# A change to a kernel

A Trainium2 kernel in raw Bass. Each change is traced through the code before it is run; then its result is given, and at the end why.

## The inputs

From the reference program:

~~~python
D_MODEL = 1024
BATCH = 1
SEQ = 256
DEPTH = 2
HEAD_DIM = 64
N_A_LAYERS = DEPTH // 2
N_B_LAYERS = DEPTH - N_A_LAYERS
MEM_LEN = 256
MEM_HEADS = 4
MEM_W = MEM_HEADS * HEAD_DIM
CONV_W = D_MODEL - MEM_W
CONV_K = 31
NSA_HEADS = (D_MODEL - MEM_W) // HEAD_DIM
NSA_W = NSA_HEADS * HEAD_DIM
NSA_KV_GROUPS = 2
HEADS_PER_GROUP = NSA_HEADS // NSA_KV_GROUPS
CMP_L = 32
CMP_STRIDE = 16
CMP_HID = 256
SEL_L = 64
N_SEL = 16
WIN = 512
Q_BLOCK = 128
D_FF = 4 * D_MODEL
KV_W = 6 * NSA_KV_GROUPS * HEAD_DIM
A_IN_W = 2 * CONV_W + MEM_W
B_IN_W = NSA_W + MEM_W + 3 * NSA_HEADS
DEPTH_2 = 1
SB_HEADS = 8
SB_HEAD_DIM = 64
MLA_HEADS = 8
QK_NOPE_DIM = 64
QK_ROPE_DIM = 32
V_HEAD_DIM = 64
Q_LORA_RANK = 256
KV_LORA_RANK = 128
SB_WIDTH = SB_HEADS * SB_HEAD_DIM
MLA_WIDTH = MLA_HEADS * V_HEAD_DIM
D_MIX = SB_WIDTH + MLA_WIDTH
IN_COLS = 3 * SB_WIDTH + Q_LORA_RANK + KV_LORA_RANK + QK_ROPE_DIM
D_FF_2 = 2816
CONV_WIDTH = 3
PLE_DIM = 256
ROPE_THETA = 10000.0
NORM_EPS = 1e-6
def setup_inputs(seed=0):
    out = dict(first_inputs(seed))
    for name, value in second_inputs(seed + 1).items():
        if name != "x":
            out[name + "_2"] = value
    return out
def setup_inputs(seed=0):
    import zlib
    import numpy as np
    out = dict(_drawn_inputs(seed))
    spreads = {}
    factors = {'mem_norm_g': 6.416,
     'mem_q_norm_g': 8.0,
     'mem_k_norm_g': 8.0,
     'a_b_glu': 8.0,
     'a_dw_b': 4.307,
     'a_ln_b': 8.0,
     'b_gate_b': 35.692,
     'b_q_norm_g': 6.946,
     'k_norm_g': 7.826,
     'cmp_pe_k': 8.0,
     'cmp_pe_v': 3.367,
     'g_q_lat_2': 8.0,
     'g_kv_lat_2': 3.636,
     'g_grp_sb_2': 12.443,
     'g_grp_mla_2': 11.003,
     'g_post_mix_2': 2.67,
     'conv_b_2': 8.0,
     'g_post_ffn_2': 2.979,
     'g_ple_gate_2': 7.978,
     'b_ple_gate_2': 64.0,
     'g_post_ple_2': 3.126}
    for name, (base, spread) in spreads.items():
        noise = np.random.default_rng([zlib.crc32(name.encode()), seed]).standard_normal(out[name].shape)
        drawn = base * np.exp(spread * noise) if base else spread * noise
        out[name] = __import__('jax').numpy.asarray(drawn.astype(out[name].dtype))
    for name, factor in factors.items():
        out[name] = (out[name] * factor).astype(out[name].dtype)
    return out
~~~

## The kernel

This version passes the check below. Parts that the changes do not touch are left out, as marked.

~~~python
import math
from contextlib import ExitStack
import numpy as np
import concourse.bass as bass
from concourse import mybir
F32 = mybir.dt.float32
F32R = mybir.dt.float32r
BF16 = mybir.dt.bfloat16
I32 = mybir.dt.int32
ALU = mybir.AluOpType
ACT = mybir.ActivationFunctionType
X_AXIS = mybir.AxisListType.X
SEQ = 256
KD = 8
TT = SEQ // 128
# ... lines 16 to 20 left out
MLP_CHUNKS = (8, 8, 8, 8)
UP_CHUNKS = (8, 8, 6)
# ... lines 23 to 28 stand in the diff
ROUNDER = 1.5 * 2.0 ** 23
SIN_LIMIT = 3.1415925
def pi_parts(value):
    parts = []
    for bits in (8, 8):
        scale = 2.0 ** (bits - math.floor(math.log2(value)))
# ... lines 35 to 39 left out
    def add(name, rows, columns, width=256, first=0, column=0):
# ... lines 41 to 74 left out
WEIGHT_BLOCKS = weight_blocks()
NBLOCKS = len(WEIGHT_BLOCKS)
DIRECT = ("cmp_k", "cmp_v", "gates", "q_up", "kv_up", "ple")
# ... lines 78 to 90 stand in the diff
for _name, _width in CONSTS:
    CONST_AT[_name] = (NCONST, _width)
# ... lines 93 to 96 left out
        self.branch, self.tt, self.heads, self.outs = branch, tt, heads, outs
        self.group, self.first, self.last = group, first, last
        self.keys = SEQ if branch == "mem" else 128 * (tt + 1)
# ... lines 100 to 102 left out
        self.keys = 128 * (tt + 1)
        self.heads = [(g, j, branch) for g, j in members for branch in range(2)]
# ... lines 105 to 107 left out
        self.first, self.last = odd == 0, odd == 1
# ... lines 109 to 111 left out
PT_RING = 6
CMP_TRANSPOSED = 5
def group_units():
    units, bursts = [], []
# ... lines 116 to 126 left out
NSA_UNITS, NSA_BURSTS = group_units()
def attention_units(kind):
    units = []
    def group(branch, tt, runs, base):
        for n, heads in enumerate(runs):
            units.append(Unit(branch, tt, heads, [h - base for h in heads], (kind, branch, tt, base),
                              n == 0, n == len(runs) - 1))
    if kind in ("mem0", "mem1"):
# ... lines 135 to 137 left out
        units = NSA_UNITS
# ... lines 139 to 143 left out
ATTENTIONS = ("mem0", "mem1", "nsa", "mla")
UNITS = {kind: attention_units(kind) for kind in ATTENTIONS}
FIRST_UNIT = {}
_n = 0
for _kind in ATTENTIONS:
    FIRST_UNIT[_kind] = _n
    _n += len(UNITS[_kind])
STAT_COL = {}
# ... lines 152 to 154 left out
        STAT_COL[_kind, _u] = _n
        _n += len(_unit.heads)
NSTAT = _n
# ... lines 158 to 161 left out
def psum_tiles():
    out = []
    def linear(stage, n, first=0):
        out.extend((stage, t) for t in range(first, first + n) if psum_of(stage, t) == (stage, t))
    def normed(name, stage, n):
        linear(stage, 2)
        linear(f"{name}.stat", 1)
# ... lines 169 to 182 stand in the diff
                linear(f"{name}.stat", 1)
                linear(f"{name}.bc", 1)
# ... lines 185 to 197 left out
    linear("mem.bc", 1)
# ... lines 199 to 216 stand in the diff
    linear("ks.stat", 1)
# ... lines 218 to 306 left out
    for kind in ("mem0", "mem1"):
# ... lines 308 to 315 left out
WEIGHT_TILES = []
# ... lines 317 to 321 left out
WEIGHTS_OF = {tile: w for w, (_, _, tile) in enumerate(WEIGHT_TILES)}
# ... lines 323 to 338 left out
def build(nc, x_in, mem_in, p_in, pos_in, consts_in, weights_in, out):
    ctx = ExitStack()
    with ctx:
# ... lines 342 to 344 left out
        def sem(name):
            if name not in semaphores:
                semaphores[name] = ctx.enter_context(nc.semaphore(name.replace(".", "_")))
            return semaphores[name]
        def flatten(t):
            return t[:, :, :].rearrange("p a b -> p (a b)")
# ... lines 351 to 353 left out
        with nc.sbuf_tensor("value_hi", [128, 2, 4, 192], F32R) as value_hi:
            pass
        act32 = sb("act32", [128, KD, SEQ])
        act_parts = sb("act_parts", [128, 2, KD, SEQ], F32R)
        act_hi, act_lo = (act_parts[:, part, :, :] for part in range(2))
        split_hi = sb("split_hi", [128, SPLIT, 1024], F32R)
        split_lo = sb("split_lo", [128, SPLIT, 1024], F32R)
        with nc.sbuf_tensor("mlp_parts", [128, 2, KD, SEQ], F32R) as mlp_parts:
            mlp_hi, mlp_lo = (mlp_parts[:, part, :, :] for part in range(2))
        with nc.sbuf_tensor("query_stack", [128, 12, SEQ], F32R) as query_stack:
# ... lines 364 to 366 left out
        sq = sb("sq", [128, KD, SEQ])
# ... lines 368 to 373 stand in the diff
            pass
        with nc.sbuf_tensor("keep_lo", [128, 4, 384], F32R) as keep_lo:
            pass
        otok = sb("otok", [128, TT, 768])
        with nc.sbuf_tensor("decays", [128, 5, 384], F32) as decays:
# ... lines 379 to 389 left out
        unused_roots = sb("unused_roots", [128, 16])
        negmax = sb("negmax", [128, NSTAT])
        rowmax = sb("rowmax", [128, NSTAT])
        rowsum = sb("rowsum", [128, NSTAT])
        rowinv = sb("rowinv", [128, 16])
        with nc.sbuf_tensor("vbd_hi", [128, 2, 384], F32R) as vbd_hi:
            pass
        tmp = sb("tmp", [128, 2, 512])
        with nc.sbuf_tensor("cmppT_hi", [128, 4, 128], F32R) as cmppT_hi, nc.sbuf_tensor("cmppT_lo", [128, 4, 128], F32R) as cmppT_lo:
            pass
        tmp2 = sb("tmp2", [128, 2, 512])
# ... lines 401 to 403 left out
        cmpbias_b = sb("cmpbias_b", [128, 32], BF16)
        gate_tok = sb("gate_tok", [128, TT, 36])
        with nc.sbuf_tensor("hidden_parts", [128, 2, 2, KD, SEQ], F32R) as hidden_parts:
            hidden_hi, hidden_lo = (hidden_parts[:, part, :, :, :] for part in range(2))
        with nc.sbuf_tensor("pt_hi", [128, 512 * PT_RING], F32R) as pt_hi, \
                nc.sbuf_tensor("vbd_lo", [128, 2, 384], F32R) as vbd_lo, nc.sbuf_tensor("beside_vbd", [128, 256], F32), \
                nc.sbuf_tensor("pt_lo", [128, 512 * PT_RING], F32R) as pt_lo, nc.sbuf_tensor("kd_lo", [128, 1024], F32R) as kd_lo_:
            pass
        with nc.sbuf_tensor("gate_weights_hi", [128, KD * 36], F32R) as gate_weights_hi, \
                nc.sbuf_tensor("gate_weights_lo", [128, KD * 36], F32R) as gate_weights_lo:
            pass
        temps = sb("temps", [128, 4 * KD * SEQ])
        hid = temps[:, :]
# ... lines 417 to 422 stand in the diff
        cmph6 = hid[:, 2304:2304 + 384].rearrange("p (c g j n) -> p c g j n", c=2, g=2, j=6)
# ... lines 424 to 455 left out
        pT = sb("pT", [128, 2, SEQ])
        pos = sb("pos", [128, SEQ], I32)
        banks = [ctx.enter_context(nc.psum_tensor(f"bank{n}", [128, 512], F32)) for n in range(NPS)]
        obanks = [ctx.enter_context(nc.psum_tensor(f"obank{n}", [128, 512], F32)) for n in range(2)]
        def const(name, a=0, n=None):
            at, width = CONST_AT[name]
            return C[:, at + a:at + (width if n is None else a + n)]
# ... lines 463 to 499 left out
        def bank(*tile):
            return banks[TILE[tile] % NPS]
# ... lines 502 to 505 left out
        def wait_tile(eng, *tile):
            eng.wait_ge(sem("psum_ready"), TILE[tile] + 1)
        def emptied(*tile):
            return sem(f"bank_emptied{TILE[tile] % NPS}")
        def wait_emptied(eng, *tile):
            eng.wait_ge(emptied(*tile), TILE[tile] // NPS + 1)
# ... lines 512 to 519 left out
        def flat(ap):
            return ap.rearrange("p a b -> p (a b)")
        def bcast(ap, n):
            return ap.unsqueeze(2).to_broadcast([ap.shape[0], ap.shape[1], n])
        def rows(ap, n):
            return ap.unsqueeze(1).to_broadcast([ap.shape[0], n, ap.shape[1]])
# ... lines 526 to 532 left out
        def wait_inverted(eng, name):
            eng.wait_ge(sem("inverted"), inverted.index(name) + 1)
# ... lines 535 to 538 left out
        def _(sp_):
            def load(b):
# ... lines 541 to 547 stand in the diff
                    sp_.wait_ge(sem("x_in" if b == 1 else "consts_in"), 16)
                load(b)
            for t in range(0, KD, 2):
                sp_.wait_ge(sem("result"), t + 2)
                sp_.dma_start(out[:, SEQ * t:SEQ * t + 2 * SEQ], flat(x[:, t:t + 2, :])).then_inc(sem("stored"), 16)
            sp_.wait_ge(sem("stored"), 16 * (KD // 2))
        @block.tensor
        def _(pe):
            def take(*tile):
                n = TILE[tile]
                if n >= NPS:
                    pe.wait_ge(sem(f"bank_emptied{n % NPS}"), n // NPS)
                return banks[n % NPS]
# ... lines 561 to 563 left out
            def mm(dst, lhsT, rhs, start=True, stop=True):
                return nc.tensor.matmul(dst, lhsT, rhs, start=start, stop=stop)
            def ready(last):
                last.then_inc(sem("psum_ready"), 1)
# ... lines 568 to 589 left out
            def linear(stage, first, count, act, arriving=None, arrivals=KD):
                for t in range(first, first + count):
                    w, kts = split_tile(stage, t)
                    dst = take(stage, t)
                    for k in range(kts):
                        if arriving is not None and t == first and k < arrivals:
                            pe.wait_ge(sem(arriving), k + 1)
                        last = product(dst[:, 0:SEQ], [part[:, k, :] for part in w], [part[:, k, :] for part in act],
                                       k == 0, k == kts - 1)
                    ready(last)
# ... lines 600 to 616 left out
            def keep_busy(dst, n):
                for _ in range(n):
                    mm(dst[:, :], ident_b[:, :], rows(cbias_b[:, :], 4))
# ... lines 620 to 646 left out
            def head_stat(name, first=0):
                nt = HEAD_NORMS[name]
                pe.wait_ge(sem(f"{name}.squares"), 1)
                dst = take(f"{name}.stat", 0)
                for tt in range(TT):
                    for k in range(nt):
                        c = tt * 2 * nt + 2 * k
                        last = mm(dst[:, c:c + 2], sq[:, first + k, 128 * tt:128 * tt + 128], const("headsel"))
                ready(last)
# ... lines 656 to 668 left out
            def transpose(dst, src):
                k = src.shape[0]
                return nc.tensor.transpose(dst, src, const("ident")[0:k, 0:k])
# ... lines 672 to 691 left out
            def probs_transposed(kind, u, n):
                slot = (FIRST_UNIT[kind] + n) % 2
                wait_emptied(pe, kind, "S", n)
                dst = take(kind, "T", n)
                for i in range(len(u.heads) * u.keys // 128):
                    last = transpose(dst[:, 128 * i:128 * i + 128], probs[:, slot, 128 * i:128 * i + 128])
                ready(last)
            def outputs(kind, u, n):
# ... lines 700 to 705 left out
                for i, h in enumerate(u.heads):
                    for k in range(nk):
# ... lines 708 to 712 left out
                        c = 128 * (i * nk + k)
# ... lines 714 to 729 stand in the diff
                    for k in range(count):
# ... lines 731 to 733 left out
            def group_scores(n):
# ... lines 735 to 737 left out
                width = 2 * u.keys
                for i, (g, j) in enumerate(u.members):
                    both = dst[:, width * i:width * i + width].rearrange("p (b k) -> p b k", b=2)
                    for part in (kd_hi, kd_lo):
                        mm(both, query_stack[:, 6 * g + j, tok], part[:, :, g, 0:u.keys], part is kd_hi, False)
                    last = mm(both[:, :, 128 * u.tt:128 * u.tt + 128], ident_b[:, :], rows(cbias_b[:, :], 2), False, True)
                ready(last)
            def compressed_scores():
                pe.wait_ge(sem("kcmp"), 1)
                pe.wait_ge(sem("cmpbias"), 1)
                for t in range(2, KD):
                    wait_emptied(pe, "b_in", t)
                for tt in range(TT):
                    dst = take("cmp.S", tt)
# ... lines 752 to 832 left out
            def chunk_of(n):
                return [part[:, n % 2, :, :] for part in (hidden_hi, hidden_lo)]
# ... lines 835 to 853 left out
            def block_ready(name, r=0):
                b = BLOCK_AT[name, r, 0]
                pe.wait_ge(sem(f"weights_in{b % RING}"), 16 * (b // RING + 1))
                _, _, kts, _, width = WEIGHT_BLOCKS[b]
# ... lines 858 to 865 left out
            full_bcast("mem")
            linear("a_in", 8, 6, projected)
# ... lines 868 to 884 stand in the diff
                    dst = take(f"{kind}.oT", tt)
# ... lines 886 to 890 left out
            for tt in range(TT):
                wait_emptied(pe, "mem0.oT", tt)
            for t in range(SPLIT):
                w, _ = split_tile("out0", t)
# ... lines 895 to 912 stand in the diff
                    if t == 0:
                        pe.wait_ge(sem("mixed0.act"), k + 1)
# ... lines 915 to 920 left out
            pe.wait_ge(sem("more_consts_in"), 16)
# ... lines 922 to 1171 left out
        def _(act):
            own = [0]
            def settle(ins):
                own[0] += 1
                ins.then_inc(sem("scalar_step"), 1)
                act.wait_ge(sem("scalar_step"), own[0])
            def do(dst, src, func, bias=0.0, scale=1.0, **more):
                return nc.scalar.activation(dst, src, func, bias=bias, scale=scale, **more)
            def copy(dst, src, scale=1.0):
                return nc.scalar.activation(dst, src, ACT.Copy, scale=scale)
            def root(name, n, dim):
                wait_tile(act, f"{name}.stat", 0)
                c = RC[name]
                do(smalls[:, c:c + n], bank(f"{name}.stat", 0)[:, 0:n], ACT.Sqrt, const("eps6"), 1.0 / dim)\
                    .then_inc(emptied(f"{name}.stat", 0), 1)
            root_loads = [0]
            def load_root():
                do(unused_roots[:, root_loads[0]:root_loads[0] + 1], const("eps6"), ACT.Sqrt)
                root_loads[0] += 1
# ... lines 1191 to 1193 left out
            def empty(tile, dst, src, func=ACT.Copy):
                wait_tile(act, *tile)
                return copy(dst, src).then_inc(emptied(*tile), 1)
            def pump(stage, t):
                split_high(act, WEIGHTS_OF[stage, t] + SPLIT)
# ... lines 1199 to 1210 left out
            def exponentials(kind, units=None):
                for n, u in enumerate(UNITS[kind]):
# ... lines 1213 to 1215 left out
                    act.wait_ge(sem("negmax"), FIRST_UNIT[kind] + n + 1)
                    if n >= 2:
                        wait_tile(act, kind, "T", n - 2)
# ... lines 1219 to 1224 left out
                    last.then_inc(emptied(kind, "S", n), 1)
            act.dma_start(flat(x[:, :, :]), x_in).then_inc(sem("x_in"), 16)
            act.dma_start(C[:, 0:FIRST_CONSTS], consts_in[:, 0:FIRST_CONSTS]).then_inc(sem("consts_in"), 16)
            act.dma_start(flat(y[:, :, :]), mem_in).then_inc(sem("mem_in"), 16)
# ... lines 1229 to 1235 stand in the diff
            for t in range(KD):
# ... lines 1237 to 1245 left out
            for c in range(CONV_TILES):
# ... lines 1247 to 1256 left out
                if c == 4:
                    wait_emptied(act, "mem.bc", 0)
                    high(flat(hidden_hi[:, 1, :, :]), flat(y[:, :, :]), "mem.high")
            for i in range(2):
                pump("a_in", 12 + i)
# ... lines 1262 to 1301 stand in the diff
                pump(stage, 1)
# ... lines 1303 to 1328 left out
            act.wait_ge(sem("more_consts_in"), 16)
# ... lines 1330 to 1374 left out
                act.wait_ge(sem("negmax"), FIRST_UNIT["mem1"] + n + 1)
# ... lines 1376 to 1447 left out
                act.wait_ge(sem("negmax"), FIRST_UNIT["nsa"] + n + 1)
# ... lines 1449 to 1647 left out
        @block.gpsimd
# ... lines 1649 to 1667 stand in the diff
            low_parts(WEIGHTS_OF["s_val", 3] + 1)
            pool.wait_ge(sem("krope.rotated"), 1)
            pool.wait_ge(sem("low_gpsimd"), LOW_ENGINE[:done[0]].count("gpsimd"))
            nc.gpsimd.tensor_copy(kcat[64:96, :, :], rows(tmp[64:96, 1, 256:512], 8)).then_inc(sem("kcat"), 1)
# ... lines 1672 to 1674 left out
        def _(dve):
# ... lines 1676 to 1679 left out
            def settle(ins=None):
                if ins is not None:
                    step(ins)
                dve.wait_ge(sem("vector_step"), own[0])
            def tt_(dst, a, b, op):
                return nc.vector.tensor_tensor(dst, a, b, op)
            def ts(dst, a, s, op, s2=None, op2=None):
                if op2 is None:
                    return nc.vector.tensor_scalar(dst, a, s, None, op)
                return nc.vector.tensor_scalar(dst, a, s, s2, op, op2)
            def stt(dst, a, s, b, op0, op1):
                return nc.vector.scalar_tensor_tensor(out=dst, in0=a, scalar=s, in1=b, op0=op0, op1=op1)
            inversions, sums = [0], [0]
            def invert(name, n):
                wait_emptied(dve, f"{name}.stat", 0)
                c = RC[name]
                assert inverted[inversions[0]] == name
                inversions[0] += 1
                nc.vector.reciprocal(rc[:, c:c + n], smalls[:, c:c + n]).then_inc(sem("inverted"), 1)
# ... lines 1699 to 1701 left out
            def pump(stage, t):
                split_low(dve, "vector", WEIGHTS_OF[stage, t] + SPLIT)
# ... lines 1704 to 1738 left out
            def normed_heads(name, srcs, dsts, gs):
                for pair in range(len(srcs) // 2):
                    wait_tile(dve, f"{name}.bc", pair)
                    for k in (2 * pair, 2 * pair + 1):
                        last = stt(dsts[k], srcs[k], gs[k], bank(f"{name}.bc", pair)[:, 256 * (k % 2):256 * (k % 2) + 256],
                                   ALU.mult, ALU.mult)
                    last.then_inc(emptied(f"{name}.bc", pair), 1)
            def heads_of(ap, outs):
# ... lines 1747 to 1773 stand in the diff
                us = group_units(kind, group)
                c0 = STAT_COL[kind, us[0][0]]
                total = sum(len(u.heads) for _, u in us)
                wait_emptied(dve, kind, "S", us[-1][0])
                settle(nc.vector.reciprocal(rowinv[:, 0:total], rowsum[:, c0:c0 + total]))
                return us
            def finish_plain(kind, group):
# ... lines 1781 to 1808 left out
            wait_emptied(dve, "mix0.bc", 0)
            conv_at, conv_ready, sum_step = [0], [0], [0, 0]
# ... lines 1811 to 1817 stand in the diff
                    if j == TAPS:
                        dve.wait_ge(sem("vector_step"), max(sum_step))
                        tt_(conv[:, c, :], conv[:, c, :], sums[1], ALU.add).then_inc(sem("conv.done"), 1)
# ... lines 1821 to 1840 left out
            def low_of_mem(half):
                dve.wait_ge(sem("mem.high"), 1)
                part = slice(4 * half, 4 * half + 4)
                low(flat(hidden_lo[:, 1, part, :]), flat(y[:, part, :]), flat(hidden_hi[:, 1, part, :]), "mem.act")
# ... lines 1845 to 1851 stand in the diff
                if c == 3:
                    invert("mem", 2)
                if c == 4:
                    for k in range(4):
# ... lines 1856 to 1862 stand in the diff
                tt_(half[:, 256:512], bank("a_in", 2 * c + 1)[:, 0:SEQ], rb[:, :], ALU.mult).then_inc(sem("glu.gate"), 1)
                if c == 4:
                    for k in range(4, KD):
# ... lines 1866 to 1872 stand in the diff
                    .then_inc(sem("glu.ready"), 1)
                conv_ready[0] += 1
# ... lines 1875 to 1898 stand in the diff
                    part = slice(128 * tt, 128 * tt + 128)
                    tt_(act_lo[:, 6:8, part], bank(f"{kind}.oT", tt)[:, 0:256].rearrange("p (a t) -> p a t", a=2),
# ... lines 1901 to 1918 stand in the diff
            def rope_angles():
                f, ang, turns, sin_arg, cos_arg = scratch
                two_pi = 2 * math.pi
                dve.wait_ge(sem("positions_in"), 16)
                settle(nc.vector.tensor_copy(f, pos[:, :]))
                settle(ts(ang, f, const("invf"), ALU.mult))
                yield
                settle(ts(turns, ang, 1.0 / two_pi, ALU.mult, ROUNDER, ALU.add))
# ... lines 1927 to 1974 left out
            dve.wait_ge(sem("more_consts_in"), 16)
# ... lines 1976 to 2029 left out
                stt(negmax[:, c:c + 2], rowmax[:, c:c + 2], -1.0, rc[:, f:f + 3:2], ALU.mult, ALU.mult).then_inc(sem("negmax"), 1)
# ... lines 2031 to 2095 left out
                    bcast(const("headblock")[0:96, :], 64), ALU.mult).then_inc(sem("vbd"), 1)
# ... lines 2097 to 2317 left out
            def beside_mla(w):
# ... lines 2319 to 2328 left out
                    last.then_inc(emptied("sb.bc", 0), 1)
# ... lines 2330 to 2336 stand in the diff
                settle(nc.vector.reciprocal(rc[:, c:c + 1], smalls[:, c + 2:c + 3]))
                ts(otok[:, tt, 0:512], otok[:, tt, 0:512], rc[:, c:c + 1], ALU.mult).then_inc(sem("mla.o"), 1)
            for tt in range(TT):
                wait_tile(dve, "mla.oT", tt)
# ... lines 2341 to 2471 left out
        return _np.concatenate(parts, axis=1)
# ... lines 2473 to 2499 left out
    for n, (name, r0, kts, c0, width) in enumerate(WEIGHT_BLOCKS):
# ... lines 2501 to 2505 left out
def _pack_consts(i):
    import numpy as _np
    out = _np.zeros((128, NCONST), _np.float32)
    def put(name, a):
        a = _np.asarray(a)
        at, width = CONST_AT[name]
        out[:a.shape[0], at:at + width] = a.reshape(a.shape[0], width)
# ... lines 2513 to 2515 left out
        return _np.concatenate([a, a], axis=0)
    for l in range(2):
        vec(f"g_mix{l}", i["norm_mix_g"][l])
        vec(f"g_mlp{l}", i["norm_mlp_g"][l])
        put(f"g_memq{l}", twice(i["mem_q_norm_g"][l])[:, None])
# ... lines 2521 to 2527 stand in the diff
    vec("g_kv", i["kv_norm_g"])
    put("b_gate", _np.tile(i["b_gate_b"][0][None, :], (128, 1)))
# ... lines 2530 to 2567 left out
def kernel(**inputs):
# ... lines 2569 to 2579 left out
    args = [nc.dram_tensor(n, a.shape, _mybir.dt.from_np(a.dtype), kind="ExternalInput").ap() for n, a in arrays.items()]
    args.append(nc.dram_tensor("out_0", [128, KD * SEQ], _mybir.dt.float32, kind="ExternalOutput").ap())
# ... lines 2582 to 2585 left out
~~~

## The check

Each version is built for the chip and then run in the instruction-level simulator with its race detector on. The run must end, and the outputs must be finite and agree with the reference within bounds. A version can fail by a data race, a semaphore race, a deadlock, NaN or inf, wrong values, a read of memory that it has not written, or a refusal by the build. The simulator fills memory that was never written with NaN and refuses most reads of bytes that still belong to an earlier tile.

## Change 1, to the kernel above

~~~diff
--- before.py
+++ after.py
@@ -23,6 +23,10 @@
 SPLIT = 4
 CONV_TILES = 6
 TAPS = 31
+OWN_CONV = 3
+SHIFTS = 4
+SHIFTED_TAPS = 8
+SHIFTED_COLS = SEQ + SHIFTS * (SHIFTED_TAPS - 1)
 PAD = TAPS - 1
 QK_SCALE = 64 ** -0.5
 MLA_SCALE = 96 ** -0.5
@@ -78,13 +82,13 @@
 BLOCK_AT = {(name, r, c): n for n, (name, r, _, c, _) in enumerate(WEIGHT_BLOCKS)}
 CONSTS = [
     ("g_mix0", 8), ("g_mix1", 8), ("g_mlp0", 8), ("g_mlp1", 8), ("g_memq0", 1), ("g_memq1", 1), ("g_memk0", 1),
-    ("g_memk1", 1), ("g_mem", 8), ("b_glu", 12), ("dw", 186), ("dw_b", 6), ("ln_g", 6), ("ln_b", 6), ("ident", 128),
+    ("g_memk1", 1), ("g_mem", 8), ("b_glu", 12), ("dw", 93), ("dw_b", 6), ("ln_g", 6), ("ln_b", 6), ("ident", 128),
     ("ones", 128), ("headsel", 2), ("eps6", 1), ("eps5", 1), ("g_kv", 8),
     ("b_gate", 36), ("g_bq", 1), ("g_k", 3), ("pe_k", 32), ("pe_v", 32), ("w2_k", 256), ("w2_v", 128),
     ("g_smix", 8), ("g_qlat", 2), ("g_kvlat", 1), ("g_sb", 4), ("g_mla", 4), ("g_postmix", 8), ("g_ffn", 8),
     ("g_postffn", 8), ("g_plegate", 8), ("b_plegate", 8), ("g_postple", 8), ("conv_b", 44), ("conv_w", 132),
     ("halfones", 128), ("swap", 96), ("invf", 1), ("cbias", 128), ("sbias", 384), ("negtri", 128), ("negones", 128),
-    ("cmpbias", 32), ("headblock", 6),
+    ("cmpbias", 32), ("headblock", 6), ("dw_shifted", 96),
 ]
 CONST_AT = {}
 NCONST = 0
@@ -169,14 +173,6 @@
         linear(stage, 1, 2)
         linear(f"{name}.bc", 1)
         linear(stage, n - 3, 3)
-    def attention(kind):
-        n = len(UNITS[kind])
-        out.append((kind, "S", 0))
-        for w in range(n + 2):
-            if w + 1 < n:
-                out.append((kind, "S", w + 1))
-            if 1 <= w <= n:
-                out.append((kind, "T", w - 1))
     def mlp(name, into, back, sizes, per):
         for n in range(len(sizes) + 1):
             if n == 0 and per == 2:
@@ -199,18 +195,27 @@
     linear("a_in", 6, 8)
     linear("mem_kv0", 2)
     linear("qm0.stat", 1)
-    linear("mem_kv0", 2, 2)
+    linear("conv.sum", 1)
     linear("qm0.bc", 1)
     linear("mk0.stat", 1)
-    linear("mem_kv1", 2)
+    linear("conv.sum", 1, 1)
     linear("mk0.bc", 1)
+    linear("conv.sum", 1, 2)
+    out.extend(("mem0", "S", n) for n in range(2))
+    linear("mem_kv0", 2, 2)
+    out.append(("mem0", "T", 0))
+    linear("mem_kv1", 1)
+    out.append(("mem0", "S", 2))
+    out.append(("mem0", "T", 1))
+    linear("mem_kv1", 1, 1)
+    out.append(("mem0", "S", 3))
+    linear("mk1.stat", 1)
+    linear("ln.mean", 1)
+    out.extend(("mem0", "T", n) for n in (2, 3))
     linear("mem_kv1", 2, 2)
-    linear("mk1.stat", 1)
-    attention("mem0")
+    linear("ln.var", 1)
     linear("mem0.oT", 2)
     linear("mk1.bc", 1)
-    linear("ln.mean", 1)
-    linear("ln.var", 1)
     linear("out0", 8)
     mlp("mlp0", "mlp_in0", "mlp_out0", MLP_CHUNKS, 1)
     normed("mix1", "kv", 6)
@@ -368,6 +373,8 @@
         mix = act32
         with nc.sbuf_tensor("keep_hi", [128, 4, 384], F32R) as keep_hi:
             pass
+        with nc.sbuf_tensor("shifted", [128, CONV_TILES - OWN_CONV, 4, SHIFTED_COLS], F32) as shifted:
+            pass
         probs = sb("probs", [128, 3, 512])
         probsT = sb("probsT", [128, 2, 512])
         with nc.sbuf_tensor("value_lo", [128, 2, 4, 192], F32R) as value_lo:
@@ -417,6 +424,7 @@
         glu = hid[:, 0:CONV_TILES * (SEQ + PAD)].rearrange("p (c t) -> p c t", c=CONV_TILES)
         conv = hid[:, 4096:4096 + 1536].rearrange("p (c t) -> p c t", c=CONV_TILES)
         conv2 = q[:, 2:8, :]
+        diagonals = [flatten(act32)[:, 0:1024], flatten(act32)[:, 1024:2048], flatten(q)[:, 1024:2048]]
         tkv = hid[:, 6656:6656 + 544].rearrange("p (a t) -> p a t", a=2)
         windows = hid[:, 1024:2048].rearrange("p (a l n) -> p a l n", a=2, l=16)
         cmph = hid[:, 2048:2176].rearrange("p (a c n) -> p a c n", a=2, c=2)
@@ -541,7 +549,18 @@
                 _, _, kts, _, width = WEIGHT_BLOCKS[b]
                 sp_.dma_start(ring[:, b % RING, 0:kts * width], weights_in[b, :, 0:kts * width])\
                    .then_inc(sem(f"weights_in{b % RING}"), 16)
+            def shifted_copies(n):
+                c = OWN_CONV + n
+                sp_.wait_ge(sem("cleared"), 2)
+                sp_.wait_ge(sem("glu.ready"), c + 1)
+                for s in range(SHIFTS):
+                    width = SHIFTED_COLS if s < SHIFTS - 1 else SHIFTED_COLS - SHIFTS
+                    for j in range(4):
+                        sp_.dma_start(shifted[32 * s:32 * s + 32, n, j, 0:width], glu[32 * j:32 * j + 32, c, s:s + width])\
+                           .then_inc(sem("conv.shifted"), 16)
             for b in range(NBLOCKS):
+                if OWN_CONV + 8 <= b < CONV_TILES + 8:
+                    shifted_copies(b - OWN_CONV - 8)
                 if b >= RING:
                     block_done(sp_, b - RING)
                 elif b >= 1:
@@ -714,16 +733,17 @@
                         last = mm(dst[:, at:at + 64], probsT[:, slot, c:c + 128], v, k == 0, k == nk - 1)
                 if u.last:
                     last.then_inc(sem("out_ready"), 1)
-            def attention(kind):
-                units = UNITS[kind]
-                scores(kind, units[0], 0)
-                for w in range(len(units) + 2):
-                    if w + 1 < len(units):
-                        scores(kind, units[w + 1], w + 1)
-                    if 1 <= w <= len(units):
-                        probs_transposed(kind, units[w - 1], w - 1)
-                    if w >= 2:
-                        outputs(kind, units[w - 2], w - 2)
+            def shifted_taps(n):
+                pe.wait_ge(sem("conv.diagonals"), 2 + n + 1)
+                pe.wait_ge(sem("conv.shifted"), 16 * 4 * SHIFTS * (n + 1))
+                dst = take("conv.sum", n)
+                blocks = diagonals[n].rearrange("p (j k c) -> p j k c", j=4, k=SHIFTED_TAPS)
+                for k in range(SHIFTED_TAPS):
+                    live = slice(0, 32 * min(SHIFTS, TAPS - SHIFTS * k))
+                    for j in range(4):
+                        last = mm(dst[32 * j:32 * j + 32, 0:SEQ], blocks[live, j, k, :],
+                                  shifted[live, n, j, SHIFTS * k:SHIFTS * k + SEQ], k == 0, k == SHIFTED_TAPS - 1)
+                ready(last)
             def query_heads_stat(name, first, count):
                 dst = take(f"{name}.stat", 0)
                 for tt in range(TT):
@@ -868,17 +888,46 @@
             pe.wait_ge(sem("mem.act"), 2)
             linear("mem_kv0", 0, 2, chunk_of(1))
             head_stat("qm0")
-            linear_tokens("mem_kv0", 2, 2, chunk_of(1))
+            shifted_taps(0)
             head_bcast("qm0")
             head_stat("mk0", 2)
-            linear("mem_kv1", 0, 2, chunk_of(1))
+            shifted_taps(1)
             head_bcast("mk0")
-            linear_tokens("mem_kv1", 2, 2, chunk_of(1))
-            head_stat("mk1", 4)
+            shifted_taps(2)
+            units = UNITS["mem0"]
             wait_emptied(pe, "qm0.bc", 0)
             wait_emptied(pe, "mk0.bc", 0)
+            for n in range(2):
+                scores("mem0", units[n], n)
+            linear_tokens("mem_kv0", 2, 2, chunk_of(1))
+            probs_transposed("mem0", units[0], 0)
+            linear("mem_kv1", 0, 1, chunk_of(1))
+            scores("mem0", units[2], 2)
+            probs_transposed("mem0", units[1], 1)
             wait_emptied(pe, "mem_kv0", 2)
-            attention("mem0")
+            outputs("mem0", units[0], 0)
+            linear("mem_kv1", 1, 1, chunk_of(1))
+            scores("mem0", units[3], 3)
+            outputs("mem0", units[1], 1)
+            head_stat("mk1", 4)
+            dst = take("ln.mean", 0)
+            for c in range(CONV_TILES):
+                if c < OWN_CONV:
+                    pe.wait_ge(sem("conv.done"), c + 1)
+                else:
+                    pe.wait_ge(sem("conv.shifted_done"), c - OWN_CONV + 1)
+                last = mm(dst[:, 0:SEQ], const("ones"), conv[:, c, :], c == 0, c == CONV_TILES - 1)
+            ready(last)
+            for n in (2, 3):
+                probs_transposed("mem0", units[n], n)
+            linear_tokens("mem_kv1", 2, 2, chunk_of(1))
+            for n in (2, 3):
+                outputs("mem0", units[n], n)
+            dst = take("ln.var", 0)
+            for c in range(CONV_TILES):
+                pe.wait_ge(sem("ln.squares"), c + 1)
+                last = mm(dst[:, 0:SEQ], const("ones"), sq[:, c, :], c == 0, c == CONV_TILES - 1)
+            ready(last)
             def mem_out_transposed(kind):
                 for tt in range(TT):
                     pe.wait_ge(sem(f"{kind}.o"), tt + 1)
@@ -895,18 +944,7 @@
                 dst = take("out0", t)
                 for k in range(CONV_TILES, KD):
                     half_products(dst, w, k, act_parts, k == CONV_TILES, False)
-            dst = take("ln.mean", 0)
-            for c in range(CONV_TILES):
-                pe.wait_ge(sem("conv.done"), c + 1)
-                last = mm(dst[:, 0:SEQ], const("ones"), conv[:, c, :], c == 0, c == CONV_TILES - 1)
-            ready(last)
-            dst = take("ln.var", 0)
-            for c in range(CONV_TILES):
-                pe.wait_ge(sem("ln.squares"), c + 1)
-                last = mm(dst[:, 0:SEQ], const("ones"), sq[:, c, :], c == 0, c == CONV_TILES - 1)
-            ready(last)
             pe.wait_ge(sem("bf16_consts"), 1)
-            keep_busy(take("out0", SPLIT), 8)
             for t in range(SPLIT):
                 w, _ = split_tile("out0", t)
                 for k in range(CONV_TILES):
@@ -1229,7 +1267,7 @@
             act.dma_start(C[:, FIRST_CONSTS:NCONST], consts_in[:, FIRST_CONSTS:NCONST]).then_inc(sem("more_consts_in"), 16)
             act.dma_start(flat(pT[:, :, :]), p_in).then_inc(sem("p_in"), 16)
             act.dma_start(pos[:, :], pos_in).then_inc(sem("positions_in"), 16)
-            act.wait_ge(sem("roots_cleared"), 1)
+            act.wait_ge(sem("cleared"), 1)
             do(unused_roots[:, 15:16], unused_roots[:, 14:15], ACT.Sqrt)
             act.wait_ge(sem("x_in"), 16)
             act.wait_ge(sem("consts_in"), 16)
@@ -1262,40 +1300,48 @@
             wait_emptied(act, "a_in", 12)
             wait_emptied(act, "a_in", 13)
             do(flat(sq[:, 0:2, :]), flat(y[:, 0:2, :]), ACT.Square).then_inc(sem("qm0.squares"), 1)
-            for l in range(2):
-                for t in range(2):
-                    empty((f"mem_kv{l}", t), y[:, 2 + 2 * l + t, :], bank(f"mem_kv{l}", t)[:, 0:SEQ])
-                    pump(f"mem_kv{l}", t)
+            def memory_key_tile(l, t):
+                empty((f"mem_kv{l}", t), y[:, 2 + 2 * l + t, :], bank(f"mem_kv{l}", t)[:, 0:SEQ])
+                pump(f"mem_kv{l}", t)
+            def memory_key_squares(l):
                 for t in range(2):
                     wait_emptied(act, f"mem_kv{l}", t)
                 do(flat(sq[:, 2 + 2 * l:4 + 2 * l, :]), flat(y[:, 2 + 2 * l:4 + 2 * l, :]), ACT.Square)\
                     .then_inc(sem(f"mk{l}.squares"), 1)
-                if l == 0:
-                    root("qm0", 8, 64)
+            def memory_values(l):
                 empty((f"mem_kv{l}", 2), flat(memv[:, l, :, :]), bank(f"mem_kv{l}", 2)[:, :])
                 for t in range(2):
                     pump(f"mem_kv{l}", 2 + t)
-                root(f"mk{l}", 8, 64)
-            exponentials("mem0")
+            for t in range(2):
+                memory_key_tile(0, t)
+            memory_key_squares(0)
+            root("qm0", 8, 64)
+            root("mk0", 8, 64)
+            exponentials("mem0", (0, 1))
+            memory_values(0)
+            memory_key_tile(1, 0)
+            exponentials("mem0", (2,))
+            memory_key_tile(1, 1)
+            memory_key_squares(1)
+            exponentials("mem0", (3,))
+            root("mk1", 8, 64)
+            for c in range(CONV_TILES):
+                act.wait_ge(sem("ln.centered"), c + 1)
+                do(sq[:, c, :], conv2[:, c, :], ACT.Square).then_inc(sem("ln.squares"), 1)
+            memory_values(1)
             def mem_out(kind):
                 for tt in range(TT):
                     wait_tile(act, f"{kind}.oT", tt)
                     copy(act_hi[:, 6:8, 128 * tt:128 * tt + 128],
                          bank(f"{kind}.oT", tt)[:, 0:256].rearrange("p (a t) -> p a t", a=2)).then_inc(sem(f"{kind}.high"), 1)
-            mem_out("mem0")
-            load_root()
-            for c in range(CONV_TILES):
-                act.wait_ge(sem("ln.centered"), c + 1)
-                do(sq[:, c, :], conv2[:, c, :], ACT.Square).then_inc(sem("ln.squares"), 1)
             wait_tile(act, "ln.var", 0)
             do(tmp[:, 0, 0:256], bank("ln.var", 0)[:, 0:SEQ], ACT.Sqrt, const("eps5"), 1.0 / 768)\
                 .then_inc(emptied("ln.var", 0), 1)
             do(unused_roots[:, 14:15], const("eps5"), ACT.Silu)
+            mem_out("mem0")
             for c in range(CONV_TILES):
                 act.wait_ge(sem("ln.scaled"), c + 1)
-                for dst in (mix, act_hi):
-                    last = do(dst[:, c, :], conv2[:, c, :], ACT.Silu, const("ln_b", c, 1), const("ln_g", c, 1))
-                last.then_inc(sem("mixed0.high"), 1)
+                do(mix[:, c, :], conv2[:, c, :], ACT.Silu, const("ln_b", c, 1), const("ln_g", c, 1)).then_inc(sem("mixed0.value"), 1)
             def norm_of(name, stage):
                 pump(stage, 0)
                 root(name, 2, 1024)
@@ -1649,19 +1695,36 @@
         def _(pool):
             def tt_(dst, a, b, op):
                 return nc.gpsimd.tensor_tensor(dst, a, b, op)
-            nc.gpsimd.memset(unused_roots[:, :], 0.0).then_inc(sem("roots_cleared"), 1)
-            nc.gpsimd.memset(glu[:, :, 0:PAD], 0.0).then_inc(sem("glu.padded"), 1)
+            nc.gpsimd.memset(unused_roots[:, :], 0.0).then_inc(sem("cleared"), 1)
+            nc.gpsimd.memset(glu[:, :, 0:PAD], 0.0).then_inc(sem("cleared"), 1)
             done = [0]
             def low_parts(upto):
                 while done[0] < min(upto, NTILES):
                     split_low(pool, "gpsimd", done[0])
                     done[0] += 1
+            pool.wait_ge(sem("more_consts_in"), 16)
+            folded_ident, stacked_ident = (flatten(tmp)[:, 512 * i:512 * i + 64 // (i + 1)] for i in range(2))
+            tt_(folded_ident, const("ident", 0, 64), const("ident", 64, 64), ALU.add).then_inc(sem("conv.diagonals"), 1)
+            pool.wait_ge(sem("conv.diagonals"), 1)
+            tt_(stacked_ident, folded_ident[:, 0:32], folded_ident[:, 32:64], ALU.add).then_inc(sem("conv.diagonals"), 1)
+            pool.wait_ge(sem("conv.diagonals"), 2)
+            def conv_diagonals(n):
+                tt_(diagonals[n].rearrange("p (b c) -> p b c", c=32), rows(stacked_ident, 32),
+                    bcast(const("dw_shifted", 32 * n, 32), 32), ALU.mult).then_inc(sem("conv.diagonals"), 1)
+            wait_inverted(pool, "mix0")
+            conv_diagonals(0)
+            low_parts(2 * SPLIT)
+            conv_diagonals(1)
             low_parts(3 * SPLIT)
-            pool.wait_ge(sem("more_consts_in"), 16)
+            conv_diagonals(2)
             nc.gpsimd.tensor_copy(ident_b[:, :], const("ident"))
             nc.gpsimd.tensor_copy(cbias_b[:, :], const("cbias"))
             nc.gpsimd.tensor_copy(cmpbias_b[:, :], const("cmpbias")).then_inc(sem("cmpbias"), 1)
             nc.gpsimd.tensor_copy(sbias_b[:, :], const("sbias")).then_inc(sem("bf16_consts"), 1)
+            low_parts(WEIGHTS_OF["out0", SPLIT - 1] + 1)
+            for c in range(CONV_TILES):
+                pool.wait_ge(sem("mixed0.value"), c + 1)
+                nc.gpsimd.tensor_copy(act_hi[:, c, :], mix[:, c, :]).then_inc(sem("mixed0.high"), 1)
             low_parts(WEIGHTS_OF["kv", 5] + 1)
             wait_tile(pool, "kv", 0)
             nc.gpsimd.memset(tkv[:, :, 256:272], 0.0).then_inc(sem("tkv.padded"), 1)
@@ -1747,27 +1810,19 @@
                 v = ap.rearrange("p (h d) -> p h d", d=64)
                 s = outs[1] - outs[0] if len(outs) > 1 else 1
                 return v[:, outs[0]:outs[-1] + 1:s, :]
-            def attention(kind, finish, between=None):
-                units = UNITS[kind]
-                scale = MLA_SCALE if kind == "mla" else QK_SCALE
-                for w in range(len(units) + 2):
-                    if w < len(units):
-                        u = units[w]
-                        nh, c = len(u.heads), STAT_COL[kind, w]
-                        wait_tile(dve, kind, "S", w)
-                        s = bank(kind, "S", w)[:, 0:nh * u.keys].rearrange("p (h k) -> p h k", h=nh)
-                        settle(nc.vector.reduce_max(rowmax[:, c:c + nh], s, X_AXIS))
-                        ts(negmax[:, c:c + nh], rowmax[:, c:c + nh], -scale, ALU.mult).then_inc(sem("negmax"), 1)
-                    if 1 <= w <= len(units):
-                        slot = (FIRST_UNIT[kind] + w - 1) % 2
-                        n = len(units[w - 1].heads) * units[w - 1].keys
-                        wait_tile(dve, kind, "T", w - 1)
-                        nc.vector.tensor_copy(probsT[:, slot, 0:n], bank(kind, "T", w - 1)[:, 0:n])\
-                            .then_inc(emptied(kind, "T", w - 1), 1)
-                    if between is not None:
-                        between(w)
-                    if w >= 2 and units[w - 2].last:
-                        finish(kind, units[w - 2].group)
+            def unit_maximum(kind, n):
+                u = UNITS[kind][n]
+                nh, c = len(u.heads), STAT_COL[kind, n]
+                wait_tile(dve, kind, "S", n)
+                s = bank(kind, "S", n)[:, 0:nh * u.keys].rearrange("p (h k) -> p h k", h=nh)
+                settle(nc.vector.reduce_max(rowmax[:, c:c + nh], s, X_AXIS))
+                ts(negmax[:, c:c + nh], rowmax[:, c:c + nh], -(MLA_SCALE if kind == "mla" else QK_SCALE), ALU.mult)\
+                    .then_inc(sem("negmax"), 1)
+            def unit_transposed(kind, n):
+                slot = (FIRST_UNIT[kind] + n) % 2
+                cols = len(UNITS[kind][n].heads) * UNITS[kind][n].keys
+                wait_tile(dve, kind, "T", n)
+                nc.vector.tensor_copy(probsT[:, slot, 0:cols], bank(kind, "T", n)[:, 0:cols]).then_inc(emptied(kind, "T", n), 1)
             def group_units(kind, group):
                 return [(n, u) for n, u in enumerate(UNITS[kind]) if u.group == group]
             def inverse_sums(kind, group):
@@ -1811,7 +1866,7 @@
             def taps(n):
                 for _ in range(n):
                     c, j = divmod(conv_at[0], TAPS + 1)
-                    if c >= conv_ready[0]:
+                    if c >= min(conv_ready[0], OWN_CONV):
                         return
                     conv_at[0] += 1
                     sums = [obanks[0][:, SEQ * i:SEQ * i + SEQ] for i in range(2)]
@@ -1845,7 +1900,7 @@
             def gate_released(c):
                 dve.wait_ge(sem("glu.ready"), c + 1)
                 dve.sem_inc(emptied("a_in", 2 * c + 1), 1)
-            dve.wait_ge(sem("glu.padded"), 1)
+            dve.wait_ge(sem("cleared"), 2)
             for c in range(CONV_TILES):
                 half = tmp2[:, c % 2, :]
                 scaled(("a_in", 2 * c), half[:, 0:256], bank("a_in", 2 * c)[:, 0:SEQ], rb[:, :])
@@ -1856,7 +1911,7 @@
                         normalise_mem(k)
                 if c == 5:
                     low_of_mem(0)
-                taps(5)
+                taps(4 if c < 4 else 2)
                 if c >= 1:
                     gate_released(c - 1)
                 wait_tile(dve, "a_in", 2 * c + 1)
@@ -1866,7 +1921,7 @@
                         normalise_mem(k)
                 if c == 5:
                     low_of_mem(1)
-                taps(5)
+                taps(4 if c < 4 else 2)
                 dve.wait_ge(sem("glu.sigmoid"), c + 1)
                 wait_emptied(dve, "a_in", 2 * c)
                 stt(glu[:, c, PAD:PAD + SEQ], half[:, 0:256], const("b_glu", c, 1), sigmoid_of(c), ALU.add, ALU.mult)\
@@ -1875,24 +1930,56 @@
             dve.wait_ge(sem("mem.act"), 2)
             for t in range(2):
                 scaled(("a_in", 12 + t), y[:, t, :], bank("a_in", 12 + t)[:, 0:SEQ], rb[:, :])
-                taps(6)
+                taps(4)
                 if t == 0:
                     gate_released(CONV_TILES - 1)
-            taps(16)
-            invert("qm0", 8)
-            taps(14)
-            normed_heads("qm0", [y[:, t, :] for t in range(2)], [q[:, t, :] for t in range(2)], [const("g_memq0")] * 2)
-            taps(4)
             def memory_keys(l):
                 normed_heads(f"mk{l}", [y[:, 2 + 2 * l + t, :] for t in range(2)], [memk[:, l, t, :] for t in range(2)],
                              [const(f"g_memk{l}")] * 2)
+            def shifted_sum(n):
+                c = OWN_CONV + n
+                wait_tile(dve, "conv.sum", n)
+                ts(conv[:, c, :], bank("conv.sum", n)[:, 0:SEQ], const("dw_b", c, 1), ALU.add).then_inc(sem("conv.shifted_done"), 1)
+                dve.wait_ge(sem("conv.shifted_done"), n + 1)
+                dve.sem_inc(emptied("conv.sum", n), 1)
+            taps(8)
+            invert("qm0", 8)
+            taps(8)
+            normed_heads("qm0", [y[:, t, :] for t in range(2)], [q[:, t, :] for t in range(2)], [const("g_memq0")] * 2)
+            shifted_sum(0)
             invert("mk0", 8)
-            taps(14)
+            taps(8)
             memory_keys(0)
-            taps(12)
-            attention("mem0", finish_plain, lambda w: taps(6))
+            shifted_sum(1)
+            taps(6)
+            shifted_sum(2)
+            unit_maximum("mem0", 0)
+            taps(1)
+            unit_maximum("mem0", 1)
+            taps(9)
+            unit_transposed("mem0", 0)
+            taps(6)
+            unit_maximum("mem0", 2)
+            unit_transposed("mem0", 1)
+            taps(OWN_CONV * (TAPS + 1))
+            unit_maximum("mem0", 3)
+            finish_plain("mem0", ("mem0", "mem", 0, 0))
+            dve.wait_ge(sem("conv.done"), OWN_CONV)
+            dve.wait_ge(sem("conv.shifted_done"), CONV_TILES - OWN_CONV)
+            wait_tile(dve, "ln.mean", 0)
+            for c in range(CONV_TILES):
+                ins = stt(conv2[:, c, :], bank("ln.mean", 0)[:, 0:SEQ], -1.0 / 768, conv[:, c, :], ALU.mult, ALU.add)
+                ins.then_inc(sem("ln.centered"), 1)
+            dve.wait_ge(sem("ln.centered"), CONV_TILES)
+            dve.sem_inc(emptied("ln.mean", 0), 1)
+            for n in (2, 3):
+                unit_transposed("mem0", n)
             invert("mk1", 8)
-            taps(10)
+            finish_plain("mem0", ("mem0", "mem", 1, 0))
+            wait_emptied(dve, "ln.var", 0)
+            settle(nc.vector.reciprocal(tmp2[:, 0, 0:256], tmp[:, 0, 0:256]))
+            for c in range(CONV_TILES):
+                tt_(conv2[:, c, :], conv2[:, c, :], tmp2[:, 0, 0:256], ALU.mult).then_inc(sem("ln.scaled"), 1)
             def mem_out(kind):
                 for tt in range(TT):
                     dve.wait_ge(sem(f"{kind}.high"), tt + 1)
@@ -1901,18 +1988,6 @@
                         act_hi[:, 6:8, part].bitcast(F32), ALU.subtract).then_inc(emptied(f"{kind}.oT", tt), 1)
             mem_out("mem0")
             memory_keys(1)
-            taps(CONV_TILES * (TAPS + 1))
-            dve.wait_ge(sem("conv.done"), CONV_TILES)
-            wait_tile(dve, "ln.mean", 0)
-            for c in range(CONV_TILES):
-                ins = stt(conv2[:, c, :], bank("ln.mean", 0)[:, 0:SEQ], -1.0 / 768, conv[:, c, :], ALU.mult, ALU.add)
-                ins.then_inc(sem("ln.centered"), 1)
-            dve.wait_ge(sem("ln.centered"), CONV_TILES)
-            dve.sem_inc(emptied("ln.mean", 0), 1)
-            wait_emptied(dve, "ln.var", 0)
-            settle(nc.vector.reciprocal(tmp2[:, 0, 0:256], tmp[:, 0, 0:256]))
-            for c in range(CONV_TILES):
-                tt_(conv2[:, c, :], conv2[:, c, :], tmp2[:, 0, 0:256], ALU.mult).then_inc(sem("ln.scaled"), 1)
             for c in range(CONV_TILES):
                 dve.wait_ge(sem("mixed0.high"), c + 1)
                 low(act_lo[:, c, :], mix[:, c, :], act_hi[:, c, :], "mixed0.act")
@@ -2330,7 +2405,15 @@
                 if w == 5:
                     dve.wait_ge(sem("sb.high"), 1)
                     low(flat(act_lo[:, 0:4, :]), flat(mix[:, 0:4, :]), flat(act_hi[:, 0:4, :]), "o.act")
-            attention("mla", finish_plain, beside_mla)
+            units = UNITS["mla"]
+            for w in range(len(units) + 2):
+                if w < len(units):
+                    unit_maximum("mla", w)
+                if 1 <= w <= len(units):
+                    unit_transposed("mla", w - 1)
+                beside_mla(w)
+                if w >= 2 and units[w - 2].last:
+                    finish_plain("mla", units[w - 2].group)
             for tt in range(TT):
                 c = RC["mla"] + tt
                 dve.wait_ge(sem("mla.root"), tt + 1)
@@ -2521,7 +2604,11 @@
         put(f"g_memk{l}", twice(i["mem_k_norm_g"][l])[:, None])
     vec("g_mem", i["mem_norm_g"])
     vec("b_glu", i["a_b_glu"][0])
-    put("dw", i["a_dw"][0].reshape(31, 6, 128).transpose(2, 1, 0).reshape(128, 186))
+    taps = i["a_dw"][0].reshape(TAPS, CONV_TILES, 128).transpose(2, 1, 0)
+    put("dw", taps[:, :OWN_CONV, :].reshape(128, OWN_CONV * TAPS))
+    shifted = _np.zeros((128, CONV_TILES - OWN_CONV, SHIFTS * SHIFTED_TAPS), _np.float32)
+    shifted[:, :, :TAPS] = taps[:, OWN_CONV:, :]
+    put("dw_shifted", shifted.reshape(4, 32, CONV_TILES - OWN_CONV, SHIFTED_TAPS, SHIFTS).transpose(4, 1, 2, 0, 3).reshape(128, 96))
     vec("dw_b", i["a_dw_b"][0])
     vec("ln_g", i["a_ln_g"][0])
     vec("ln_b", i["a_ln_b"][0])
~~~

### Trace

1. The diff, in order.
- Constants: `OWN_CONV = 3`, `SHIFTS = 4`, `SHIFTED_TAPS = 8`, `SHIFTED_COLS = 284`. "dw" shrinks from 186 to 93 and "dw_shifted" adds 96 columns.
- `psum_tiles`: mem0 attention unrolled, `conv.sum` 0..2 added, `ln.mean` and `ln.var` moved earlier.
- SBUF: overlay `shifted` [128,3,4,284]; `diagonals` over `act32` and `q[:, 4:8]`.
- SP: `shifted_copies(n)` before blocks 11, 12, 13; semaphore `conv.shifted`.
- PE: `shifted_taps`, unrolled mem0, moved LN sums, `keep_busy` dropped.
- ACT: reordered memory work; one Silu into `mix`.
- Pool: identity folding in `tmp`, `conv_diagonals`, copies `mix` to `act_hi`; both memsets increment `cleared`.
- DVE: `unit_maximum`, `unit_transposed`, `shifted_sum`, new tap counts, and an equivalent unrolling for mla.
- Packing: `dw_shifted`.

2. Indices of the shifted copy. `glu` has 256+30 = 286 columns. For s=0 and s=2 the source is `s:s+284`, ending at 284 and 286. For s=3 the width is 280, ending at 283. The product reads `4k:4k+256`: k=0 ends at 256, k=6 at 280, k=7 at 284. At k=7 `live` is 32*min(4, 3) = 96 partitions, so the s=3 rows, written only to 280, are not read. In bounds and written.

3. Weights. `transpose(4, 1, 2, 0, 3)` of (j, r, n, k, s) gives (s, r, n, j, k), hence partition 32s+r and column 32n+8j+k hold tap 4k+s of channel 32j+r. The identity fold leaves a one at column p%32. Output 32j+r at t sums w[4k+s]*glu[t+4k+s], the intended filter. `shifted_sum` adds `dw_b`; the own channels use 3*31 = 93 weights. Values agree.

4. Accumulation. Are four open groups in one bank a fault? Each j writes `dst[32 * j:32 * j + 32]`, a separate quadrant. The Trainium skill's PSUM page says `first_mm` clears per bank and written quadrant, so the interleaved starts at k=0 are independent. Operands are fp32 from SBUF partition 0, outputs start at 0/32/64/96. Legal.

5. PSUM order. Number from mem_kv0.0 as 0, taking the two value tiles as one: qm0.stat 2, sum0 3, qm0.bc 4, mk0.stat 5, sum1 6, mk0.bc 7, sum2 8, S0 9, S1 10, kv0.2 11, T0 12, kv1.0 13, S2 14, T1 15, kv1.1 16, S3 17, mk1.stat 18, ln.mean 19, T2 20, T3 21, kv1.2 22, ln.var 23. The PE calls match. With six banks (the value of NPS is left out, two more are obanks), S0 needs sum0 emptied, T1 needs S0, S3 needs kv0.2, ln.mean needs kv1.0, T3 needs T1, ln.var needs S3. Each is emptied by ACT or DVE before that engine waits on the later tile. DVE `finish_plain` for group 0 waits for outputs(1), which PE issues before ln.mean. ACT waits `ln.centered` before `memory_values(1)`; DVE centres before T2. No cycle in this model.

6. SP waits. Copy 0 waits `glu.ready` 4, copy 2 waits 6; the a_in blocks that feed them are earlier than block 11 if blocks are two tiles wide. RING and `block_done` are left out. No cycle shows.

7. Overlays. `shifted` takes 3*4*284*4 = 13632 bytes; `probs` and `probsT` take 6144+4096 = 10240, so the end lies under `otok`. Is `probs` written while PE reads `shifted`? exp(0) follows `negmax`, which follows S0's `psum_ready`, which PE issues after `shifted_taps(2)`, and the TensorE page says matmuls complete in program order. Closed. `diagonals[2]` in `q[:, 4:8]` is read before DVE overwrites `conv2`, since `shifted_sum(2)` waited on the last sum. The early readers of `act32`, and `sigmoid_of`, are left out, so overlaps with them stay open.

8. LN and mix. `sq[:, 4:6]` is read by mk1.stat before `root("mk1")` passes, so the ACT squares are safe. `act_hi` is now written by Pool after `mixed0.value` c+1, and DVE still waits `mixed0.high`. The copy stays in each core's own partitions. Closed.

9. `cleared`. ACT waits 1 and DVE and SP wait 2. Both increments come from Pool in queue order, and each core finishes its share of the first memset before the second, so value 1 means the roots are zeroed.

10. `conv.diagonals`. Pool increments to 1, 2, then 3, 4, 5; PE waits 3, 4, 5. One engine, ordered. Closed.

11. `conv.shifted`. `.then_inc(sem("conv.shifted"), 16)` runs 16 times per n: 256 per call. PE waits 256, 512, 768. May the wait for 256 be met by copies of n=1? `shifted_copies(1)` waits only `cleared` and `glu.ready` 5; nothing in it waits `conv.shifted` 256. Between the calls lie `block_done(11 - RING)` and a weight load. For that wait to help, block 11-RING would have to be released after `shifted_taps(0)`; PE needs `mem_kv0` tiles before it, and splitting runs ahead of PE. `glu.ready` 5 is raised by DVE in the a_in loop, before PE reaches sum0. So 32 transfers can be in flight on one semaphore.

12. The Trainium skill's DMA page says completion is not FIFO per issuing engine, that two DMAs in flight sharing one semaphore let a later one's early engine completions fill the count, and asks for one semaphore per in-flight slot. With 15 transfers of n=0 complete and one pending, one completed transfer of n=1 raises the value to 256, and PE would read an unlanded 32-partition slice. The wait for 512 has the same hole with n=2. The final 768 is exact.

13. Contrast with other printed DMA uses: `weights_in{b % RING}` has one semaphore per slot, with a reload after `block_done`; `stored` is waited on only at its full total. Neither leaves a partial wait open to later transfers.

14. Weighing. Arithmetic, bounds and bank order hold. The fault met first is at `pe.wait_ge(sem("conv.shifted"), 16 * 4 * SHIFTS * (n + 1))` for n=0, a wait that increments of another copy can meet. In time the copies of n=0 probably land long before PE arrives, so values would likely be right, but no printed line orders the increments, and a race detector should object. The hidden overlaps in `act32` and `tmp` are the lesser risk. Forecast: a semaphore race.

Verdict before the run: it fails with a semaphore race (chance of passing: 37 in 100).

### Result

The version failed with a semaphore race.

~~~text
SemaphoreRace: PE (I-1006) waits for semaphore $110 conv_shifted >= 256, which can be met by SP (I-82) (incremented it to 16), SP (I-83) (incremented it to 32), SP (I-84) (incremented it to 48), SP (I-85) (incremented it to 64), SP (I-86) (incremented it to 80), SP (I-87) (incremented it to 96), SP (I-88) (incremented it to 112), SP (I-89) (incremented it to 128), SP (I-90) (incremented it to 144), SP (I-91) (incremented it to 160), SP (I-92) (incremented it to 176), SP (I-93) (incremented it to 192), SP (I-94) (incremented it to 208), SP (I-95) (incremented it to 224), SP (I-96) (incremented it to 240), SP (I-97) (incremented it to 256) and also by SP (I-85) (incremented it to 64), SP (I-86) (incremented it to 80), SP (I-87) (incremented it to 96), SP (I-88) (incremented it to 112), SP (I-89) (incremented it to 128), SP (I-90) (incremented it to 144), SP (I-91) (incremented it to 160), 
~~~

## Trying a fix

Steps 11 and 12 found this: PE (I-1006) makes the n = 0 wait, SP (I-82) to (I-97) are its sixteen copies, and the alternative set, which is cut, omits I-82 to I-84. SP must wait for earlier copies; separate semaphores exhaust the build's supply.

~~~diff
--- before.py
+++ after.py
@@ -552,4 +552,6 @@
             def shifted_copies(n):
                 c = OWN_CONV + n
+                if n:
+                    sp_.wait_ge(sem("conv.shifted"), 16 * 4 * SHIFTS * n)
                 sp_.wait_ge(sem("cleared"), 2)
                 sp_.wait_ge(sem("glu.ready"), c + 1)
~~~

SP issues the copies of n = 1 after the value 256 and those of n = 2 after 512. The increments that PE does not count are thus ordered after those it counts, and each SP wait has only its own complete total to meet. No semaphore is added. The copies awaited depend on nothing later, so no deadlock follows from these waits. A hidden second fault in the overlays over `act32`, `q` or `tmp`, or in the reordered tiles, is the main risk. Chance of passing: 77 in 100.

The patched version passed the check.

The run confirms that the added SP wait closes the race and that no second fault hid behind it. The patched version was not run on a chip. It cures the fault; successive batches no longer overlap, and SP's later weight loads queue behind that wait. "separate semaphores exhaust the build's supply" rests on no printed line or run, and "must wait" is too strong: one semaphore per batch, awaited at its full count, would also close the race, provided the build's supply has room for them or others are freed first.

## Why change 1 failed

The rule that decides the case is in the Trainium skill's DMA page: completion is not FIFO per issuing engine, and two DMAs in flight on one semaphore can fill each other's count. Before the change there was no `conv.shifted`, and so no partial wait on it.

An increment outside a wait's count is safe when it is ordered after the wait, or after the increments that the wait counted. The SP wait before each later batch supplies that order. On a chip PE could read slices of `shifted` that have not landed, so the harm is real, though not run.

The trace in hindsight. Steps 11 and 12 decided it, and the contrast in step 13 holds: `stored` is awaited only at its total, 64. The patched version keeps the lines behind the doubts on `act32`, `sigmoid_of`, `tmp` and the bank order, and its pass settles them for the simulator. Step 5 rested on an NPS that is left out, step 6 on unseen `RING`, `block_done` and block widths, and step 14's timing remark was a guess.

To carry over. When a change issues batches of DMAs on one semaphore and waits for partial totals, check that each later batch is ordered after the partial wait or after the full count of the batches before it, or that each batch has its own semaphore awaited at its full count.
